# A change to a kernel

A Trainium2 kernel in raw Bass. Each change is traced through the code before it is run; then its result is given, and at the end why.

## The inputs

From the reference program:

~~~python
D_MODEL = 1024
BATCH = 1
SEQ = 256
DEPTH = 1
HEAD_DIM = 64
MOBA_HEADS = 8
DSA_HEADS = 8
N_HEADS = MOBA_HEADS + DSA_HEADS
MIX_WIDTH = N_HEADS * HEAD_DIM
MOBA_WIDTH = MOBA_HEADS * HEAD_DIM
DSA_WIDTH = DSA_HEADS * HEAD_DIM
MOBA_BLOCK = 256
MOBA_TOPK = 3
IDX_HEADS = 4
IDX_DIM = 64
DSA_TOPK_MAX = 256
N_BUCKETS = 32
MAX_DISTANCE = 4096
PEER_HEADS = 8
PEER_NKEYS = 128
PEER_EXPERTS = PEER_NKEYS * PEER_NKEYS
PEER_DKEY = 256
PEER_TOPK = 16
Q_CHUNK = 128
T_CHUNK = 128
EPS = 1e-6
PROJ_SIZES = (MOBA_WIDTH, MOBA_WIDTH, MOBA_WIDTH, DSA_WIDTH, DSA_WIDTH, DSA_WIDTH,
              IDX_HEADS * IDX_DIM, IDX_DIM, IDX_HEADS)
PROJ_WIDTH = 3 * MOBA_WIDTH + 3 * DSA_WIDTH + IDX_HEADS * IDX_DIM + IDX_DIM + IDX_HEADS
DEPTH_2 = 2
N_MIXERS = 2
ROPE_THETA = 10000.0
NORM_EPS = 1e-6
Q_BLOCK = 128
NSA_Q_HEADS = D_MODEL // HEAD_DIM
NSA_KV_HEADS = 4
NSA_GROUP = NSA_Q_HEADS // NSA_KV_HEADS
CMP_BLOCK = 32
CMP_STRIDE = 16
CMP_HIDDEN = 4 * HEAD_DIM
SEL_BLOCK = 64
def setup_inputs(seed=0):
    out = dict(first_inputs(seed))
    for name, value in second_inputs(seed + 1).items():
        if name != "x":
            out[name + "_2"] = value
    return out
def setup_inputs(seed=0):
    import zlib
    import numpy as np
    out = dict(_drawn_inputs(seed))
    spreads = {}
    factors = {'norm_attn': 7.068,
     'norm_ffn': 6.368,
     'norm_final': 7.559,
     'nsa_phi_b1_2': 44.17,
     'nsa_phi_b2_2': 41.144,
     'swa_sinks_2': 12.721,
     'ada_b_2': 3.611,
     'norm_g_2': 2.931,
     'nsa_cmp_pe_2': 4.271}
    for name, (base, spread) in spreads.items():
        noise = np.random.default_rng([zlib.crc32(name.encode()), seed]).standard_normal(out[name].shape)
        drawn = base * np.exp(spread * noise) if base else spread * noise
        out[name] = __import__('jax').numpy.asarray(drawn.astype(out[name].dtype))
    for name, factor in factors.items():
        out[name] = (out[name] * factor).astype(out[name].dtype)
    return out
~~~

## The kernel

This version passes the check below. Parts that the changes do not touch are left out, as marked.

~~~python
from contextlib import ExitStack
import numpy as np
import concourse.bass as bass
from concourse import mybir
F32 = mybir.dt.float32
F32R = mybir.dt.float32r
BF16 = mybir.dt.bfloat16
I32 = mybir.dt.int32
U32 = mybir.dt.uint32
ALU = mybir.AluOpType
ACT = mybir.ActivationFunctionType
AX = mybir.AxisListType.X
P = 128
D = 1024
DB = D // P
T = 256
TT = T // P
# ... lines 18 to 25 left out
HIGHS = 4
LEAD = 4
PEER_HEADS, NKEYS, TOPK = 8, 128, 16
# ... lines 29 to 42 left out
FIRST_CHUNK = {}
CHUNKS = 0
for _name, _n in STREAM:
    FIRST_CHUNK[_name] = CHUNKS
    CHUNKS += _n
LAST_OF_Y = [FIRST_CHUNK["out1"] + 7, FIRST_CHUNK["v"] + NKEYS - 1, FIRST_CHUNK["out2"] + 7, FIRST_CHUNK["mlp2"] + 63,
             FIRST_CHUNK["out3"] + 7, FIRST_CHUNK["mlp3"] + 63]
# ... lines 50 to 57 stand in the diff
SH1, SC1, G1, SH2, SC2, G2 = range(6)
ADA_VECS = 18
# ... lines 60 to 92 left out
    first = [16, 23, 32, 46, 64, 91, 128, 182]
# ... lines 94 to 100 left out
A_XN = 0
# ... lines 102 to 141 left out
A_RAW = 5120
# ... lines 143 to 152 left out
A_TURN = 18944
# ... lines 154 to 164 left out
A_SINK = 27624
A_NF = 27648
# ... lines 167 to 172 stand in the diff
A_ACC3 = {15: A_WIN, 16: A_WIN + D, 14: A_WIN + 2 * D, 17: A_WIN + 3 * D}
ADA_ORDER = [*range(5), 12, 13, 5, *A_ACC2, 15, 16, 14, 17]
ADA_ROWS = {0: A_Y, 1: A_ACC + 5 * D, 4: 6 * D}
ADA_BEFORE = dict(start=0, qk1=DB, mixer1=2 * DB, out1=3 * DB, wq=4 * DB, peer=6 * DB, layer2=7 * DB, mlp2=13 * DB)
def two_blocks(nc, a):
    ctx = ExitStack()
    with ctx:
        def sb(name, shape, dt=F32):
            return ctx.enter_context(nc.sbuf_tensor(name, shape, dt))
# ... lines 182 to 185 left out
        S = Sem()
# ... lines 187 to 201 left out
        HT = at("ht", "ht", [P, DB, T])
        HTL = at("ht_low", "ht", [P, DB, T], F32R)
        HTH = at("ht_high", "hth", [P, DB, T], F32R)
# ... lines 205 to 209 left out
        X = sb("X", [P, TT, D])
# ... lines 211 to 214 left out
        small = sb("small", [P, 80])
# ... lines 216 to 221 left out
        gate = sb("gate", [P, 4, DB])
        iw = sb("iw", [P, 2, 4])
        negmax = sb("negmax", [P, 2, 4])
        sums = sb("sums", [P, 2, 4])
# ... lines 226 to 231 stand in the diff
        pickT = sb("pickT", [P, 4, T])
        banks = ctx.enter_context(nc.psum_tensor("banks", [P, 8, 512], F32))
        bias_rows = nc.dram_tensor("bias_rows", (16, ROW_COLS), F32, kind="Internal")
        ident = const[:, C_IDENT:C_IDENT + P]
# ... lines 236 to 253 left out
        XN = A(A_XN, TT, D)
        ZN = A(A_Y2, TT, D)
        XN2 = A(A_HIDDEN, TT, D)
# ... lines 257 to 268 left out
        def y_wait(engine, n, t, hf):
            if t and hf:
                engine.wait_ge(S["chunk_used"], LAST_OF_Y[n] + 1)
# ... lines 272 to 278 left out
        def xt(n, b):
            return banks[:, xt_bank(n, b), (b % 2) * T:(b % 2 + 1) * T]
        SUM_BANK = {0: 5, 1: 5, 2: 7, 3: 5, 4: 5, 5: 7, 6: 3, 7: 6, 8: 7, 9: 7, 10: 6}
# ... lines 282 to 295 left out
        PR = A(A_P, 2, 4, T)
# ... lines 297 to 305 left out
        GA = arena[:, :].rearrange("p (j t) -> p j t", j=NKEYS)
        ROPE_POS, ROPE_ANG, ROPE_RND, COS, SIN = (onehot[:].rearrange("p s w q c -> p (s w q c)")[:, i * T:(i + 1) * T] for i in range(5))
        Q2 = A(A_Q, DB, T)
        RAW = A(A_RAW, 3, T)
        KD = A(A_KD, 8, T)
        KC, VC = A(A_KC, 2, T), A(A_VC, 2, T)
# ... lines 312 to 314 left out
        TURN = A(A_TURN, T)
# ... lines 316 to 318 left out
        PACKED = A(A_P, 2, 4, T)[:, :, 0, 0:P]
# ... lines 320 to 323 left out
        WIKH, WIKL = narrow[:, 0], narrow[:, 1]
        NARROW_T = A(A_SCORE, T)
        WGH, WGL = narrow[:, 0, :, 0:48], narrow[:, 1, :, 0:48]
        RELU = A(A_RELU, 2, T)
# ... lines 328 to 350 left out
        chunk = FIRST_CHUNK
        OUTS = {}
        n_out = 0
        for name, n in [("qk1", 18), ("wq", 16), ("u", NKEYS), ("nsa", 16), ("up2", 32), ("swa", 10), ("up3", 32)]:
# ... lines 355 to 360 stand in the diff
            sp.dma_start(cvec[:], a["cvec"]).then_inc(S["c_loaded"], 16)
            sp.dma_start(X[:], a["x"].rearrange("a (t p) d -> p (a t) d", p=P)).then_inc(S["x_loaded"], 16)
            def load_chunk(c, more=0):
                s = c % SLOTS
                sp.wait_ge(S["chunk_used"], more + (c - SLOTS + 1))
                src = a["stream"][c] if isinstance(more, int) else a["stream"][bass.ds(more + c, 1)].rearrange("o p n -> (o p) n")
                sp.dma_start(ring[:, s, :], src).then_inc(S[f"slot{s}"], 16)
            def load_ada(i, slots, used, chunk_of_ada, landed, more=0):
                if used is not None:
                    sp.wait_ge(S["ada_used"], more + used)
                src = a["ada"][chunk_of_ada] if isinstance(more, int) else \
                    a["ada"][bass.ds(more + chunk_of_ada, 1)].rearrange("o p n -> (o p) n")
                sp.dma_start(A(slots[i % 2], D), src).then_inc(S[f"{landed}{i % 2}"], 16)
            for c in range(2 * DB):
# ... lines 375 to 378 left out
                sp.dma_start(A(ADA_START[c % STARTS], D), a["ada"][k if kind == "row" else DB + k]).then_inc(S[f"ada1_slot{c % STARTS}"], 16)
# ... lines 380 to 395 left out
            def load_ada_att1(k):
                slot = k % len(ADA_ATT1)
                sp.dma_start(A(ADA_ATT1[slot], D), a["ada"][3 * DB + k]).then_inc(S[f"ada_att1_slot{slot}"], 16)
# ... lines 399 to 483 left out
            for t in range(TT):
                for hf in range(2):
                    sp.wait_ge(S["x_ready"], x_group(6, t, hf))
                    sp.dma_start(a["out"][0, t * P:(t + 1) * P, cols[hf]], X[:, t, cols[hf]]).then_inc(S["stored"], 16)
            sp.wait_ge(S["stored"], 16 * 2 * TT)
        @block.gpsimd
        def _(pool):
            def low(c, more=0):
                pool.wait_ge(S["high_ready"], more + (NTH_SPLIT[c] + 1))
                pool.tensor_tensor(WL[:, c % SLOTS, :], ring[:, c % SLOTS, :], WH[:, c % HIGHS, :], ALU.subtract)\
                    .then_inc(S["low_by_pool"], 1)
            def lows(lo, hi):
                rounds = (hi - lo) // SLOTS
                if rounds:
                    with pool.Fori(0, rounds) as r:
                        for s in range(SLOTS):
                            low(lo + s, r * SLOTS)
# ... lines 501 to 518 stand in the diff
                pe.wait_ge(S[f"slot{c % SLOTS}"], 16 * (c // SLOTS + 1))
            def arrived_split(c, more=0):
                if c in NTH_BY_DVE:
                    pe.wait_ge(S["low_by_dve"], more + (NTH_BY_DVE[c] + 1))
                else:
                    pe.wait_ge(S["low_by_pool"], more + (NTH_BY_POOL[c] + 1))
                return WH[:, c % HIGHS, :], WL[:, c % SLOTS, :]
            def passes(out, w, x, start, stop, **kw):
                (wh, wl), (xh, xl) = w, x
                pe.matmul(out, wh, xh, start=start, stop=False, **kw)
                pe.matmul(out, wh, xl, start=False, stop=False, **kw)
# ... lines 530 to 540 stand in the diff
                m.then_inc(S["chunk_used"], 1)
# ... lines 542 to 555 stand in the diff
                return HTH[:, k, tile[t]], HTL[:, k, tile[t]]
            def norm_transpose(n, between=lambda: None):
                for t in range(TT):
                    if t:
# ... lines 560 to 574 stand in the diff
            def ada_columns(accs, call):
                n = len(accs)
# ... lines 577 to 596 left out
            def ada_turned(n, call):
                pe.wait_ge(S["ada_rows_taken"], ROW_CALLS.index(call) + 1)
# ... lines 599 to 601 left out
            def deep(name, chunks, cols, per=1, ready=None, y=None, rows_after=(), bank=0):
                lead = LEAD if y is not None else 0
                for c in range(chunks - lead):
# ... lines 605 to 613 left out
                    m.then_inc(S["chunk_used"], 1)
# ... lines 615 to 636 left out
            def scores(s, keys, queries):
# ... lines 638 to 647 left out
                outs = [banks[:, 2 * (n % 2) + j % 2, (j // 2) * T:(j // 2) * T + w] for j in range(4)]
# ... lines 649 to 727 left out
            def bias_by_distance():
# ... lines 729 to 731 left out
                pe.wait_ge(S["const_loaded"], 16)
# ... lines 733 to 747 left out
            pe.wait_ge(S["ada_used"], ADA_BEFORE["qk1"])
            for b in range(DB):
                m = pe.matmul(banks[:, 5, 2 * b + 1:2 * b + 2], ACC1[:, 1, b * P:(b + 1) * P], ones[:, 0:1], start=True, stop=True)
            m.then_inc(S["ada_summed"], 1)
# ... lines 752 to 761 stand in the diff
            for t in range(TT):
                m = pe.transpose(banks[:, 5, t * P:t * P + 68], NARROW_T[0:68, tile[t]], ident[0:68, 0:68])
# ... lines 764 to 771 left out
            pe.wait_ge(S["out_taken"], OUTS["qk1"] + 18)
# ... lines 773 to 790 left out
            deep("out1", 8, D, ready=lambda k: y_ready(0, k), y=0, rows_after=[(0, 2)])
            def summed_1():
                pe.wait_ge(S["ada_used"], ADA_BEFORE["wq"])
# ... lines 794 to 805 stand in the diff
                    if t == 0 and hp % 8 == 0:
                        arrived(chunk["subkeys"] + hp // 8)
# ... lines 808 to 812 left out
                    if t == 1 and hp % 8 == 7:
                        m.then_inc(S["chunk_used"], 1)
                    elif hp % 4 == 3:
                        m.then_inc(S["sk_ready"], 1)
            u0, o0 = chunk["u"], OUTS["u"]
# ... lines 818 to 873 left out
            for t in range(TT):
                for j in range(NKEYS - LEAD, NKEYS):
# ... lines 876 to 878 left out
                    if t:
                        m.then_inc(S["chunk_used"], 1)
            def rope(units, u0, raw0, more):
                for i, (raw, kind, par) in enumerate(units):
                    u = u0 + i
                    pe.wait_ge(S["out_taken"], raw0 + raw + 1)
# ... lines 885 to 897 left out
            def roped_product(name, n, units, u0, norm, beside={}):
                by = {}
                for i, u in enumerate(units):
                    by.setdefault(u[0], []).append((i, u))
                def between(m):
                    for i, u in by.get(m - 1, []):
# ... lines 904 to 917 stand in the diff
                                   columns_of(w, hf * 512, 512), first, last)
                        if last and not (t and hf):
                            m.then_inc(S["y_part"], 1)
                    return m
                def down(c, j, first=False, more=0):
                    w = arrived_split(c, more * 2)
                    pe.wait_ge(S["hidden_ready"], more + (h0 + j + 1))
# ... lines 925 to 939 stand in the diff
                        w = arrived_split(c0 + 32 + j)
                        pe.wait_ge(S["hidden_ready"], h0 + j + 1)
                        m = down_tile(w, j, t, False, j == 31)
                        if t:
                            m.then_inc(S["chunk_used"], 1)
# ... lines 945 to 965 left out
            pe.wait_ge(S["out_taken"], OUTS["nsa"] + 16)
            deep("nsa_v", 4, 512, per=2, bank=6)
            def phi_hidden():
# ... lines 969 to 971 left out
                for q in range(4):
# ... lines 973 to 975 left out
                    for l in range(4):
                        for kv in range(2):
# ... lines 978 to 980 left out
                            if l == 3:
                                m.then_inc(S["chunk_used"], 1)
# ... lines 983 to 1018 left out
            deep("out2", 8, D, ready=lambda k: y_ready(8, k), y=2, rows_after=[(2, 2), (3, 3)])
            def summed_3(used, vecs, call):
                pe.wait_ge(S["ada_used"], used)
# ... lines 1022 to 1031 stand in the diff
                    m = pe.transpose(banks[:, 4, t * P:(t + 1) * P], TURN[:, tile[t]], ident)
                m.then_inc(S["values_turned"], 1)
            roped_product("swa", 10, ROPES3, ROPE2, 4, beside={2: turn_values})
            pe.wait_ge(S["vv_taken"], 3)
            attention(att3, lambda s, h: KD[:, h // 8, :], lambda s, h: Q2[:, h // 2, :],
                      lambda s, h, kt: VV[:, kt, (h // 8) * HD:(h // 8 + 1) * HD])
# ... lines 1038 to 1044 stand in the diff
            def square_sum(n, t):
                if n:
                    act.wait_ge(S["x_ready"], x_group(n - 1, t, 1))
                src = ZN[:, t, :] if n == 3 else X[:, t, :]
# ... lines 1049 to 1053 left out
                act.activation(small[:, 16 + 2 * n + t:17 + 2 * n + t], small[:, 2 * n + t:2 * n + t + 1], ACT.Sqrt,
                               scale=1.0 / D, bias=small[:, 14 + t:15 + t] if n == 3 else epsc[:]).then_inc(S["rms_ready"], 1)
            def x_squares(n, t):
                junk = XN[:, t, :] if n == 1 else SQUARES
                part, at = 72 + 2 * (n % 2) + t, 2 * n + t
                for hf in range(2):
                    act.wait_ge(S["x_ready"], x_group([0, 3, 4, 5][HALVED.index(n)], t, hf))
# ... lines 1061 to 1064 left out
                act.wait_ge(S["x_bias"], 2 * HALVED.index(n) + t + 1)
                act.activation(small[:, 16 + at:17 + at], small[:, at:at + 1], ACT.Sqrt,
                               scale=1.0 / D, bias=small[:, part + 4:part + 5]).then_inc(S["rms_ready"], 1)
            def y_squares(k, t):
                at = 2 * (k % 2) + t
                part, rest, bias, rms = (small[:, i + at:i + at + 1] for i in (48, 64, 68, 52))
# ... lines 1071 to 1073 left out
                act.activation(bias, part, ACT.Identity, scale=1.0 / D, bias=epsc[:]).then_inc(S["y_bias"], 1)
                y_wait(act, 2 + k, t, 1)
                act.activation(SQUARES[:, cols[1]], y_part(t, 1), ACT.Square, accum_out=rest).then_inc(S["y_sums"], 1)
                act.wait_ge(S["y_sums"], 4 * k + 2 * t + 2)
                act.wait_ge(S["y_bias"], 2 * k + t + 1)
                act.activation(rms, rest, ACT.Sqrt, scale=1.0 / D, bias=bias).then_inc(S["y_rms"], 1)
            def take_ada(n, call):
                act.wait_ge(S["ada_rows_ready"], ROW_CALLS.index(call) + 1)
# ... lines 1082 to 1086 left out
            def high(c, more=None):
                slot, n = f"slot{c % SLOTS}", 16 * (c // SLOTS + 1)
                act.wait_ge(S[slot], n if more is None else more * 16 + n)
                act.activation(WH[:, c % HIGHS, :], ring[:, c % SLOTS, :], ACT.Copy).then_inc(S["high_ready"], 1)
            def used(c, more=None, between=lambda: None):
                act.wait_ge(S["chunk_used"], c + 1 if more is None else more * SLOTS + (c + 1))
                between()
                if c + HIGHS in NTH_SPLIT:
                    high(c + HIGHS, more)
            def scaled(n):
# ... lines 1097 to 1117 stand in the diff
                act.wait_ge(S["negmax_ready"], n + 1)
                if n >= 2:
                    act.wait_ge(S["probs_transposed"], n - 1)
                for j in range(4):
                    bank, col = (j // 2, j % 2) if s["kind"] == "cmp" else (j % 2, j // 2)
                    dst = PACKED[:, n % 2, 32 * j:32 * j + w] if s["kind"] == "cmp" else PR[:, n % 2, j, 0:w]
# ... lines 1124 to 1130 left out
            def take_probs(s):
# ... lines 1132 to 1136 left out
                if s["kind"] == "cmp":
                    act.activation(PT[:, n % 2, 0, 0, :], banks[:, 4, 0:P], ACT.Copy).then_inc(S["pt_taken"], 1)
                else:
                    act.activation(PT[:, n % 2, :, 0:kts, :],
                                   banks[:, 4:6, :].rearrange("p b (j k c) -> p (b j) k c", j=2, k=2)[:, :, 0:kts, :],
                                   ACT.Copy).then_inc(S["pt_taken"], 1)
# ... lines 1143 to 1205 left out
            outs = banks[:, 4:6, :].rearrange("p a b -> p (a b)")[:, T:T + 4 * P]
            act.activation(outs, outs, ACT.Relu).then_inc(S["index_taken"], 1)
            act.wait_ge(S["index_ready"], 2)
            outs = banks[:, 6:8, :].rearrange("p a b -> p (a b)")
# ... lines 1210 to 1247 left out
            def experts(first, last):
                c0, o0 = chunk["u"], OUTS["u"]
# ... lines 1250 to 1301 left out
            def gated_high(j, more=0):
                src = GA[:, j, :] if isinstance(more, int) else GA[:, bass.ds(more + j, 1), :].rearrange("p o t -> p (o t)")
                act.activation(gated(j)[:, 0, :], src, ACT.Copy).then_inc(S["ga_high_ready"], 1)
# ... lines 1305 to 1307 left out
            act.wait_ge(S["out_taken"], OUTS["u"] + NKEYS)
# ... lines 1309 to 1336 left out
            for m in range(16):
                used(chunk["nsa"] + m)
                o = OUTS["nsa"] + m
                if m in (2, 3):
                    dst, scale = VC[:, m - 2, :], 1.0
                else:
# ... lines 1343 to 1349 stand in the diff
                if m == 5:
                    act.wait_ge(S["rope_done"], 2)
                    for kv, src in ((0, KC), (1, VC)):
                        if kv:
                            act.wait_ge(S["out_taken"], OUTS["nsa"] + 4)
# ... lines 1355 to 1363 left out
            for t in range(TT):
                act.activation(VV[:, t, :], banks[:, 6 + t, :], ACT.Copy).then_inc(S["vv_taken"], 1)
# ... lines 1366 to 1370 left out
            def beside_att2(i):
                if i == 2:
# ... lines 1373 to 1377 left out
                    for j in range(4):
                        rows = slice(32 * j, 32 * j + N_CMP)
                        act.activation(VCC[rows, :, j // 2, (j % 2) * HD:(j % 2 + 1) * HD],
                                       banks[rows, 7, T:2 * T].rearrange("p (g c) -> p g c", g=4), ACT.Copy).then_inc(S["cmp_taken"], 1)
                if i >= len(att2) - HIGHS:
                    used(chunk["phi"] + 8 + i - len(att2))
# ... lines 1384 to 1406 stand in the diff
                x_squares(4 + k, 0)
                used(first + 1)
# ... lines 1409 to 1420 left out
            for m in range(10):
                used(chunk["swa"] + m)
# ... lines 1423 to 1429 stand in the diff
                    act.activation(VV[:, :, 0:P], banks[:, 4, 0:T].rearrange("p (t c) -> p t c", t=2), ACT.Copy)\
                        .then_inc(S["vv_taken"], 1)
# ... lines 1432 to 1439 left out
        def _(dve):
# ... lines 1441 to 1459 left out
            def ada_piece(i, used, landed, slots, acc, layer, more=0, landed_more=0):
                dve.wait_ge(S[f"{landed}{i % 2}"], landed_more + 16 * (i // 2 + 1))
                dve.wait_ge(S["ada_used"], more + used)
# ... lines 1463 to 1471 left out
            def scale_column(n, norm_row):
                layer, kind = divmod(n, 2)
                v = 6 * layer + (SC2 if kind else SC1)
                dve.scalar_tensor_tensor(out=scl[:, n, :], in0=mod[:, v, :], scalar=1.0, in1=norms[:, norm_row, :],
                                         op0=ALU.add, op1=ALU.mult).then_inc(S["scl_ready"], 1)
            def normalise(k, t):
                dve.wait_ge(S["rms_ready"], rms_count(k, t))
# ... lines 1479 to 1487 stand in the diff
                dve.tensor_scalar(small[:, part + 4:part + 5], small[:, part:part + 1], 1.0 / D, EPS, ALU.mult, ALU.add)\
                    .then_inc(S["x_bias"], 1)
            def low(c, more=0):
                dve.wait_ge(S["high_ready"], more + (NTH_SPLIT[c] + 1))
                dve.tensor_tensor(WL[:, c % SLOTS, :], ring[:, c % SLOTS, :], WH[:, c % HIGHS, :], ALU.subtract)\
                    .then_inc(S["low_by_dve"], 1)
            def shift_banks(n):
# ... lines 1495 to 1513 stand in the diff
            def maxima(s):
                n, w = s["n"], width(s)
                dve.wait_ge(S["scores_ready"], n + 1)
                order = "p a (h c) -> p a h c" if s["kind"] == "cmp" else "p a (h c) -> p h a c"
                src = banks[:, 2 * (n % 2):2 * (n % 2) + 2, :].rearrange(order, h=2)[:, :, :, 0:w]
                if s["kind"] != "swa":
                    dve.tensor_reduce(negmax[:, n % 2, :], src, AX, ALU.max, negate=True).then_inc(S["negmax_ready"], 1)
# ... lines 1521 to 1523 left out
                dve.scalar_tensor_tensor(out=negmax[:, n % 2, :], in0=sink, scalar=-1.0, in1=negmax[:, n % 2, :],
                                         op0=ALU.mult, op1=ALU.min).then_inc(S["negmax_ready"], 1)
# ... lines 1526 to 1544 left out
            def y_low(s):
                dve.wait_ge(S["y_high_ready"], s["unit"] + 1)
                y = slice(2 * s["g"], 2 * s["g"] + 2), tile[s["t"]]
                dve.tensor_tensor(HTL[:, y[0], y[1]], banks[:, 6 + s["unit"] % 2, 0:T].rearrange("p (j c) -> p j c", j=2),
                                  HTH[:, y[0], y[1]], ALU.subtract).then_inc(S["y_low_ready"], 1)
# ... lines 1550 to 1570 left out
            link(dve.reciprocal(ctmp[:], ctmp[:]))
            dve.tensor_tensor(csilu[:], cvec[:], ctmp[:], ALU.mult).then_inc(S["csilu_ready"], 1)
# ... lines 1573 to 1578 stand in the diff
                    dve.wait_ge(S["rows_ready"], 1)
                    dve.tensor_tensor(A(A_R, ROW_COLS)[0:16, :], banks[0:16, 4, 0:ROW_COLS],
# ... lines 1581 to 1594 left out
            dve.tensor_copy(ident_b[:], ident).then_inc(S["bf16_ready"], 1)
# ... lines 1596 to 1603 left out
            for t in range(TT):
                src = banks[:, 5, t * P:t * P + 64]
# ... lines 1606 to 1612 left out
            for t in range(TT):
# ... lines 1614 to 1624 left out
                dve.tensor_scalar(sel_b[:, t, 0:w], sc, PICKED / 2, NEG, ALU.is_gt, ALU.mult).then_inc(S["sel_ready"], 1)
# ... lines 1626 to 1640 left out
            def residual1(k, t):
                dve.wait_ge(S["gate_rows_taken"], k + 1)
                for hf in range(2):
                    y_wait(dve, k, t, hf)
                    dve.tensor_tensor(y_part(t, hf), y_part(t, hf), gate_rows(k)[:, cols[hf]], ALU.mult).then_inc(S["y_gated1"], 1)
                for hf in range(2):
                    dve.wait_ge(S["y_gated1"], 4 * k + 2 * t + hf + 1)
                    dve.tensor_tensor(X[:, t, cols[hf]], y_part(t, hf), X[:, t, cols[hf]], ALU.add).then_inc(S["x_ready"], 1)
# ... lines 1649 to 1652 left out
            for t in range(TT):
                residual1(0, t)
                x_bias(1, t)
                if t == 0:
                    low(chunk["wq"])
# ... lines 1658 to 1667 stand in the diff
                dve.wait_ge(S["ada_used"], ADA_BEFORE["wq"] + k)
                add_ada(k % DB, A(ADA_WQ[slot], D), A(A_ACC_WQ[k // DB], D), 1)
# ... lines 1670 to 1684 left out
            for t in range(TT):
# ... lines 1686 to 1698 left out
                dve.tensor_tensor(tops[t], tops[t], posf, ALU.subtract).then_inc(S["top_shifted"], 1)
# ... lines 1700 to 1712 left out
            for i in range(3):
                for t in range(TT):
                    src = (tops[t] if i == 2 else picks[t][i]).rearrange("p a b -> p (a b)")
# ... lines 1716 to 1739 left out
                dve.tensor_tensor(g, banks[:, 6 + o % 2, 0:T], g, ALU.mult).then_inc(S["out_taken"], 1)
# ... lines 1741 to 1768 left out
            def gated_low(j, more=0):
                src = GA[:, j, :] if isinstance(more, int) else GA[:, bass.ds(more + j, 1), :].rearrange("p o t -> p (o t)")
# ... lines 1771 to 1841 left out
            def rope(units, u0, dst, only=None):
                for i, (raw, kind, par) in enumerate(units):
# ... lines 1844 to 1851 left out
                    dve.tensor_tensor(t1, x, COS, ALU.mult)
                    link(dve.tensor_tensor(t2, banks[:, u % 4, T:2 * T], SIN, ALU.mult))
# ... lines 1854 to 1860 stand in the diff
                dve.tensor_scalar(X[:, t, :], ZN[:, t, :], small[:, 32 + t:33 + t], None, ALU.mult)
            mod_columns([11], 6)
# ... lines 1863 to 1880 left out
            dve.tensor_scalar(GATE[:, 0, 0:48:3], GATE[:, 0, 0:48:3], valid[:, 0:1], None, ALU.mult).then_inc(S["gates2_ready"], 1)
# ... lines 1882 to 1891 left out
            def residual2(k, t):
# ... lines 1893 to 1901 left out
                for hf in range(2):
                    dve.wait_ge(S["y_gated"], 4 * k + 2 * t + hf + 1)
                    dve.scalar_tensor_tensor(out=X[:, t, cols[hf]], in0=(XN if k else XN2)[:, t, cols[hf]], scalar=r, in1=X[:, t, cols[hf]],
                                             op0=ALU.mult, op1=ALU.add).then_inc(S["x_ready"], 1)
            def branch_end(k, first):
                for t in range(TT):
                    residual2(k, t)
                    x_bias(4 + k, t)
                    if t == 0:
                        low(first)
                    norm(4 + k, t)
# ... lines 1913 to 1922 stand in the diff
                ada_piece(i, ADA_BEFORE["mlp2"] + i, "ada_mlp", ADA_LAYER3, acc, 1,
                          0 if r is None else r * DB, 0 if r is None else r * (16 * DB // 2))
            def hidden(name):
                c0, o0, base = chunk["mlp" + name], OUTS["up" + name], 32 * (int(name) - 2)
                def ada(j, r=None):
                    if name == "2":
                        ada_mlp(j + 4, r)
                def one(j, more=0):
                    s = j % 2
                    dve.wait_ge(S["out_taken"], more + (o0 + j + 1))
                    done = more + (base + j + 1)
                    dve.tensor_tensor(RELU[:, s, :], RELU[:, s, :], RELU[:, s, :], ALU.mult).then_inc(S["relu_squared"], 1)
                    dve.wait_ge(S["relu_squared"], done)
                    dve.tensor_copy(HIDH[:, j % HIDS, :], RELU[:, s, :]).then_inc(S["hidden_high"], 1)
# ... lines 1937 to 1957 stand in the diff
            dve.wait_ge(S["ada_summed"], 8)
            dve.tensor_tensor(mod[:, 8, :], banks[:, SUM_BANK[7], T:T + DB], ada_b[:, 8, :], ALU.add).then_inc(S["mod_ready"], 1)
# ... lines 1960 to 1984 left out
def kernel(**inputs):
# ... lines 1986 to 1988 left out
    def blocks(m):
        k, n = m.shape
        return m.reshape(k // D, DB, P, n // P, P).transpose(3, 0, 2, 1, 4).reshape(-1, P, D)
    def columns(m, *ranges):
# ... lines 1993 to 1999 stand in the diff
    stream = np.concatenate([
        blocks(columns(wi, (0, 1024), (1536, 2560), (3072, 3328))),
        columns(wi, (1024, 1536), (2560, 3072)).reshape(DB, P, D),
# ... lines 2003 to 2016 left out
    ada = np.concatenate([m.reshape(DB, P, 6, D).transpose(2, 0, 1, 3).reshape(48, P, D)
                          for m in (w["w_ada"][0], w["ada_w_2"][0], w["ada_w_2"][1])])
    ada = ada.reshape(ADA_VECS, DB, P, D)[ADA_ORDER].reshape(-1, P, D)
# ... lines 2020 to 2042 left out
~~~

## The check

Each version is built for the chip and then run in the instruction-level simulator with its race detector on. The run must end, and the outputs must be finite and agree with the reference within bounds. A version can fail by a data race, a semaphore race, a deadlock, NaN or inf, wrong values, a read of memory that it has not written, or a refusal by the build. The simulator fills memory that was never written with NaN and refuses most reads of bytes that still belong to an earlier tile.

## Change 1, to the kernel above

~~~diff
--- before.py
+++ after.py
@@ -50,8 +50,9 @@
 WHOLE = [FIRST_CHUNK[name] + i for name in ("subkeys", "phi") for i in range(dict(STREAM)[name])]
 SPLIT = [c for c in range(CHUNKS) if c not in WHOLE]
 NTH_SPLIT = {c: i for i, c in enumerate(SPLIT)}
-BY_DVE = [FIRST_CHUNK[name] + i for name, first, n in [("qk1", 0, 2), ("wq", 0, 16), ("v", HIGHS, NKEYS + 2), ("out2", 0, HIGHS), ("mlp2", 0, 64 + 2),
-                                                    ("mlp3", 0, 64)] for i in range(first, n)]
+BY_DVE = [FIRST_CHUNK[name] + i for name, first, n in [("qk1", 0, 2), ("wq", 0, 1), ("wq", 3, 16), ("v", HIGHS, NKEYS + 1), ("out2", 0, HIGHS),
+                                                    ("mlp2", 0, 1), ("mlp2", 3, 64 + 1), ("mlp3", 0, 1), ("mlp3", 3, 64)]
+          for i in range(first, n)]
 BY_POOL = [c for c in SPLIT if c not in BY_DVE]
 NTH_BY_DVE = {c: i for i, c in enumerate(BY_DVE)}
 NTH_BY_POOL = {c: i for i, c in enumerate(BY_POOL)}
@@ -167,6 +168,9 @@
 A_HIDDEN = 8192
 A_HIDDEN_LOW = 9216
 HIDS = 4
+BLOCK_ORDER = [0, 1, 2, 3, 7, 4, 5, 6]
+DVE_BLOCKS = [0, 7]
+ACT_BLOCKS = [b for b in range(DB) if b not in DVE_BLOCKS]
 A_RELU = 16384
 ADA_LAYER3 = [A_NF + D, A_NF + 2 * D]
 A_ACC2 = {v: i * D for i, v in enumerate([8, 9, 10, 6, 7, 11])}
@@ -226,6 +230,7 @@
         rsum = sb("rsum", [P, 2, 4])
         dsink = sb("dsink", [P, 2, 4])
         epsc = sb("epsc", [P, 1])
+        rdiag = sb("rdiag", [P, TT, P])
         ones_row = sb("ones_row", [1, 60])
         one_of = sb("one_of", [P, 12])
         valid = sb("valid", [P, 4])
@@ -355,6 +360,9 @@
             OUTS[name] = n_out
             n_out += n
         ROPE2, ROPE3 = len(ROPES2), len(ROPES3)
+        PAIRED = [OUTS[name] for name in ("wq", "nsa", "up2", "swa", "up3")]
+        def out_home(n):
+            return banks[:, 2 if n in PAIRED else 6 + n % 2, 0:T]
         block = ctx.enter_context(nc.Block())
         @block.sync
         def _(sp):
@@ -501,18 +509,23 @@
                 for c in range(lo + rounds * SLOTS, hi):
                     low(c)
             def split_done(n):
-                pool.wait_ge(S["ht_by_dve"], 12 * (n + 1))
+                pool.wait_ge(S["ht_low"], DB * (n + 1))
             pool.wait_ge(S["low_by_dve"], 2)
             lows(2, chunk["wq"])
+            lows(chunk["wq"] + 1, chunk["wq"] + 3)
             split_done(1)
             lows(chunk["u"], chunk["v"])
             lows(chunk["v"], chunk["v"] + HIGHS)
+            low(chunk["nsa"] + 1)
             split_done(2)
             lows(chunk["nsa"] + 2, chunk["phi"])
             pool.memset(A(A_VCC, D + 4 * 2 * N_CMP), 0.0).then_inc(S["cmp_zeroed"], 1)
             lows(chunk["out2"] + HIGHS, chunk["mlp2"])
+            lows(chunk["mlp2"] + 1, chunk["mlp2"] + 3)
+            low(chunk["swa"] + 1)
             split_done(4)
             lows(chunk["swa"] + 2, chunk["mlp3"])
+            lows(chunk["mlp3"] + 1, chunk["mlp3"] + 3)
         @block.tensor
         def _(pe):
             def arrived(c):
@@ -530,11 +543,9 @@
                 return pe.matmul(out, wl, xh, start=False, stop=stop, **kw)
             def columns_of(w, lo, n):
                 return w[0][:, lo:lo + n], w[1][:, lo:lo + n]
-            def chunk_blocks(c, out, rhs, more=0, ready=None, middle=None):
+            def chunk_blocks(c, out, rhs, more=0, middle=None):
                 w = arrived_split(c, more)
                 for k in range(DB):
-                    if ready:
-                        ready(k)
                     if middle and k == DB // 2:
                         middle()
                     m = passes(out, columns_of(w, k * P, P), rhs(k), k == 0, k == DB - 1)
@@ -542,14 +553,29 @@
             def out_bank(n, more=None):
                 if more is None:
                     if n >= 2:
-                        pe.wait_ge(S["out_taken"], n - 1)
+                        pe.wait_ge(S["out_taken"], n - 2 if n - 2 in PAIRED else n - 1)
                 else:
                     pe.wait_ge(S["out_taken"], more + (n - 1))
-                return banks[:, 6 + n % 2, 0:T]
-            def product(name, n, rhs, ready, between=lambda m: None):
-                for m in range(n):
-                    chunk_blocks(chunk[name] + m, out_bank(OUTS[name] + m), rhs, ready=None if m else ready)
-                    between(m)
+                return out_home(n)
+            def first_pair(c, o, norm):
+                ws = [arrived_split(c + i) for i in range(2)]
+                outs = [out_bank(o + i) for i in range(2)]
+                for i, k in enumerate(BLOCK_ORDER):
+                    wait_high(norm, k)
+                    for (wh, wl), out in zip(ws, outs):
+                        pe.matmul(out, wh[:, k * P:(k + 1) * P], HTH[:, k, :], start=i == 0, stop=False)
+                        pe.matmul(out, wl[:, k * P:(k + 1) * P], HTH[:, k, :], start=False, stop=False)
+                    pe.wait_ge(S["ht_low"], DB * norm + i + 1)
+                    for (wh, wl), out in zip(ws, outs):
+                        m = pe.matmul(out, wh[:, k * P:(k + 1) * P], HTL[:, k, :], start=False, stop=i == DB - 1)
+                        if i == DB - 1:
+                            m.then_inc(S["chunk_used"], 1)
+            def product(name, n, rhs, norm, between=lambda m: None):
+                first_pair(chunk[name], OUTS[name], norm)
+                for m in range(2, n):
+                    chunk_blocks(chunk[name] + m, out_bank(OUTS[name] + m), rhs)
+                    for i in range(m + 1) if m == 2 else [m]:
+                        between(i)
             def h_rhs(k):
                 return HTH[:, k, :], HTL[:, k, :]
             def h_tile(k, t):
@@ -560,15 +586,17 @@
                         between()
                     pe.wait_ge(S["xn_ready"], TT * n + t + 1)
                     for b in range(DB):
-                        m = pe.transpose(xt(n, b)[:, tile[t]],
-                                         (XN2 if n in (2, 3) else XN)[:, t, b * P:(b + 1) * P], ident)
+                        m = pe.matmul(xt(n, b)[:, tile[t]], (ZN if n == 2 else X)[:, t, b * P:(b + 1) * P], rdiag[:, t, :],
+                                      start=True, stop=True)
                         if t == TT - 1 and b % 2:
                             m.then_inc(S["xt_ready"], 1)
             def y_ready(units, k):
                 pe.wait_ge(S["y_low_ready"], units + 2 * (k // 2) + 2)
-            def h_ready(n, k):
-                pe.wait_ge(S["hth_by_act"], 6 * n + min(k + 1, 6))
-                pe.wait_ge(S["ht_by_dve"], 12 * n + 5 + k)
+            def wait_high(n, k):
+                if k in DVE_BLOCKS:
+                    pe.wait_ge(S["hth_by_dve"], 2 * n + DVE_BLOCKS.index(k) + 1)
+                else:
+                    pe.wait_ge(S["hth_by_act"], 6 * n + ACT_BLOCKS.index(k) + 1)
             def keep_busy(n, bank):
                 for _ in range(n):
                     pe.matmul(banks[:, bank, :], ident_b[:], const[:, 0:T].bitcast(BF16), start=True, stop=True)
@@ -752,10 +780,11 @@
             pe.wait_ge(S["rows_taken"], 1)
             w = arrived_split(chunk["qk1"])
             out = out_bank(OUTS["qk1"])
-            for k in range(DB):
-                h_ready(0, k)
-                passes(out, columns_of(w, k * P, P), h_rhs(k), k == 0, k == DB - 1)
-                m = passes(banks[0:68, 4, 0:T], (WIKH[:, k, :], WIKL[:, k, :]), h_rhs(k), k == 0, k == DB - 1)
+            for i, k in enumerate(BLOCK_ORDER):
+                wait_high(0, k)
+                pe.wait_ge(S["ht_low"], i + 1)
+                passes(out, columns_of(w, k * P, P), h_rhs(k), i == 0, i == DB - 1)
+                m = passes(banks[0:68, 4, 0:T], (WIKH[:, k, :], WIKL[:, k, :]), h_rhs(k), i == 0, i == DB - 1)
             m.then_inc(S["chunk_used"], 1)
             chunk_blocks(chunk["qk1"] + 1, out_bank(OUTS["qk1"] + 1), h_rhs)
             pe.wait_ge(S["narrow_taken"], 1)
@@ -794,12 +823,12 @@
                 ada_columns([ACC1[:, v, :] for v in range(3, 5)], 2)
             pe.wait_ge(S["gate_rows_taken"], 1)
             norm_transpose(1, summed_1)
-            keep_busy(6, 13 - SUM_BANK[2])
+            keep_busy(2, 13 - SUM_BANK[2])
             def summed_wq(m):
                 if m == 13:
                     pe.wait_ge(S["ada_used"], ADA_BEFORE["peer"])
                     ada_columns([A(first, D) for first in A_ACC_WQ], 3)
-            product("wq", 16, h_rhs, lambda k: h_ready(1, k), summed_wq)
+            product("wq", 16, h_rhs, 1, summed_wq)
             pe.wait_ge(S["out_taken"], OUTS["wq"] + 16)
             for t in range(TT):
                 for hp in range(16):
@@ -904,14 +933,14 @@
                         rope([u], u0 + i, OUTS[name], 0)
                     if m in beside:
                         beside[m]()
-                product(name, n, h_rhs, lambda k: h_ready(norm, k), between)
+                product(name, n, h_rhs, norm, between)
                 for m in (n - 1,):
                     for i, u in by.get(m, []):
                         rope([u], u0 + i, OUTS[name], 0)
             def mlp(name, norm):
                 c0, o0, h0 = chunk["mlp" + name], OUTS["up" + name], 32 * (int(name) - 2)
-                def up(c, n, more=None, ready=None):
-                    chunk_blocks(c, out_bank(n, more), h_rhs, more=0 if more is None else more * 2, ready=ready)
+                def up(c, n, more=None):
+                    chunk_blocks(c, out_bank(n, more), h_rhs, more=0 if more is None else more * 2)
                 def down_tile(w, j, t, first, last):
                     for hf in range(2):
                         m = passes(y_part(t, hf), (HIDH[:, j % HIDS, tile[t]], HIDL[:, j % HIDS, tile[t]]),
@@ -925,15 +954,15 @@
                     for t in range(TT):
                         m = down_tile(w, j, t, first, False)
                     m.then_inc(S["chunk_used"], 1)
-                up(c0, o0, ready=lambda k: h_ready(norm, k))
+                first_pair(c0, o0, norm)
                 for j in range(4):
-                    up(c0 + 1 + 2 * j, o0 + 1 + j)
-                    down(c0 + 2 + 2 * j, j, first=j == 0)
+                    up(c0 + 2 + 2 * j, o0 + 2 + j)
+                    down(c0 + 3 + 2 * j, j, first=j == 0)
                 with pe.Fori(0, 6) as r:
                     for j in range(4, 8):
-                        up(c0 + 1 + 2 * j, o0 + 1 + j, more=r * 4)
-                        down(c0 + 2 + 2 * j, j, more=r * 4)
-                for j in range(29, 32):
+                        up(c0 + 2 + 2 * j, o0 + 2 + j, more=r * 4)
+                        down(c0 + 3 + 2 * j, j, more=r * 4)
+                for j in range(30, 32):
                     up(c0 + 28 + j, o0 + j)
                 for t in range(TT):
                     for j in range(32 - LEAD, 32):
@@ -1022,10 +1051,10 @@
                 ada_columns([A(A_ACC3[v], D) for v in vecs], call)
             pe.wait_ge(S["gate_rows_taken"], 4)
             norm_transpose(3, lambda: ada_columns([A(A_ACC2[v], D) for v in (9, 10)], 8))
-            keep_busy(6, 13 - SUM_BANK[8])
+            keep_busy(2, 13 - SUM_BANK[8])
             mlp("2", 3)
             norm_transpose(4, lambda: summed_3(ADA_BEFORE["mlp2"] + 4 * DB, (14, 17), 9))
-            keep_busy(6, 13 - SUM_BANK[9])
+            keep_busy(2, 13 - SUM_BANK[9])
             def turn_values():
                 pe.wait_ge(S["out_taken"], OUTS["swa"] + 2)
                 for t in range(TT):
@@ -1038,7 +1067,7 @@
             deep("out3", 8, D, ready=lambda k: y_ready(16, k), y=4, rows_after=[(4, 2), (5, 3)])
             pe.wait_ge(S["gate_rows_taken"], 6)
             norm_transpose(5, lambda: summed_3(ADA_BEFORE["mlp2"] + 4 * DB, (15, 16), 10))
-            keep_busy(6, 13 - SUM_BANK[10])
+            keep_busy(2, 13 - SUM_BANK[10])
             mlp("3", 5)
         @block.scalar
         def _(act):
@@ -1097,21 +1126,21 @@
                 layer, kind = divmod(n, 2)
                 act.wait_ge(S["scl_ready"], n + 1)
                 v = 6 * layer + (SH2 if kind else SH1)
-                def take_high(b):
-                    act.wait_ge(S["ht_by_act"], 6 * n + b + 1)
+                def take_high(i):
+                    b = ACT_BLOCKS[i]
+                    act.wait_ge(S["ht_by_act"], 6 * n + i + 1)
                     act.activation(HTH[:, b, :], HT[:, b, :], ACT.Copy).then_inc(S["hth_by_act"], 1)
-                for b in range(6):
+                for i, b in enumerate(ACT_BLOCKS):
                     act.wait_ge(S["xt_ready"], DB // 2 * n + b // 2 + 1)
                     act.activation(HT[:, b, :], xt(n, b), ACT.Identity,
                                    scale=scl[:, n, b:b + 1], bias=mod[:, v, b:b + 1]).then_inc(S["ht_by_act"], 1)
-                    if b:
-                        take_high(b - 1)
+                    if i:
+                        take_high(i - 1)
                 take_high(5)
             def take(name, n, dst, func=ACT.Copy, scale=lambda m: 1.0, between=lambda m: None):
                 for m in range(n):
                     used(chunk[name] + m)
-                    o = OUTS[name] + m
-                    act.activation(dst(m), banks[:, 6 + o % 2, 0:T], func, scale=scale(m)).then_inc(S["out_taken"], 1)
+                    act.activation(dst(m), out_home(OUTS[name] + m), func, scale=scale(m)).then_inc(S["out_taken"], 1)
                     between(m)
             def exps(s):
                 n, w = s["n"], width(s)
@@ -1343,7 +1372,7 @@
                     dst, scale = RAW[:, m % 3, :], 0.125 if 4 <= m < 12 else 1.0
                     if m >= 3 and m - 3 in last_unit:
                         act.wait_ge(S["rope_done"], last_unit[m - 3] + 1)
-                act.activation(dst, banks[:, 6 + o % 2, 0:T], ACT.Copy, scale=scale).then_inc(S["out_taken"], 1)
+                act.activation(dst, out_home(o), ACT.Copy, scale=scale).then_inc(S["out_taken"], 1)
                 if m == 14:
                     act.wait_ge(S["gate_products"], 1)
                     act.activation(TURN[0:48, :], banks[0:48, 4, 0:T], ACT.Copy).then_inc(S["gate_turning"], 1)
@@ -1384,23 +1413,24 @@
             attention(att2, take_hidden, beside_att2)
             def hidden(name):
                 c0, o0, base = chunk["mlp" + name], OUTS["up" + name], 32 * (int(name) - 2)
-                def take_relu(c, j, more=None):
-                    used(c, more)
+                def relu(j, more=None):
                     if more is not None:
                         act.wait_ge(S["hidden_ready"], more * 4 + (base + j - 1))
                     elif j >= 2:
                         act.wait_ge(S["hidden_ready"], base + j - 1)
-                    act.activation(RELU[:, j % 2, :], banks[:, 6 + (o0 + j) % 2, 0:T], ACT.Relu).then_inc(S["out_taken"], 1)
-                take_relu(c0, 0)
+                    act.activation(RELU[:, j % 2, :], out_home(o0 + j) if j < 2 else banks[:, 6 + (o0 + j) % 2, 0:T], ACT.Relu)\
+                        .then_inc(S["out_taken"], 1)
+                for j in range(2):
+                    used(c0 + j, None, lambda: relu(j))
                 for j in range(4):
-                    take_relu(c0 + 1 + 2 * j, j + 1)
-                    used(c0 + 2 + 2 * j)
+                    used(c0 + 2 + 2 * j, None, lambda: relu(j + 2))
+                    used(c0 + 3 + 2 * j)
                 with act.Fori(1, 7) as r:
                     for j in range(4):
-                        take_relu(c0 + 1 + 2 * j, j + 1, r)
-                        used(c0 + 2 + 2 * j, r)
-                for j in range(29, 32):
-                    take_relu(c0 + 28 + j, j)
+                        used(c0 + 2 + 2 * j, r, lambda: relu(j + 2, r))
+                        used(c0 + 3 + 2 * j, r)
+                for j in range(30, 32):
+                    used(c0 + 28 + j, None, lambda: relu(j))
             def branch_end(k, first):
                 y_squares(k, 0)
                 used(first)
@@ -1423,7 +1453,7 @@
                 o = OUTS["swa"] + m
                 if m >= 3 and m - 3 in last_unit:
                     act.wait_ge(S["rope_done"], last_unit[m - 3] + 1)
-                act.activation(TURN if m == 1 else RAW[:, m % 3, :], banks[:, 6 + o % 2, 0:T], ACT.Copy, scale=0.125 if m > 1 else 1.0)\
+                act.activation(TURN if m == 1 else RAW[:, m % 3, :], out_home(o), ACT.Copy, scale=0.125 if m > 1 else 1.0)\
                     .then_inc(S["out_taken"], 1)
                 if m == 3:
                     act.wait_ge(S["values_turned"], 1)
@@ -1479,9 +1509,7 @@
                 link(dve.reciprocal(small[:, 32 + t:33 + t], small[:, 16 + 2 * k + t:17 + 2 * k + t]))
             def norm(k, t):
                 normalise(k, t)
-                dst, src = XN2 if k in (3, 4) else XN, ZN if k == 3 else X
-                dve.tensor_scalar(dst[:, t, :], src[:, t, :], small[:, 32 + t:33 + t], None, ALU.mult)\
-                    .then_inc(S["xn_ready"], 1)
+                dve.tensor_scalar(rdiag[:, t, :], ident, small[:, 32 + t:33 + t], None, ALU.mult).then_inc(S["xn_ready"], 1)
             def x_bias(n, t):
                 part = 72 + 2 * (n % 2) + t
                 dve.wait_ge(S["act_sums"], SQUARED[n] + 2 * t + 1)
@@ -1495,19 +1523,31 @@
                 layer, kind = divmod(n, 2)
                 v = 6 * layer + (SH2 if kind else SH1)
                 dve.wait_ge(S["scl_ready"], n + 1)
-                for b in (6, 7):
+                def block(b):
                     dve.wait_ge(S["xt_ready"], DB // 2 * n + b // 2 + 1)
                     dve.tensor_scalar(HT[:, b, :], xt(n, b), scl[:, n, b:b + 1],
                                       mod[:, v, b:b + 1], ALU.mult, ALU.add).then_inc(S["ht_by_dve"], 1)
-                for b in (6, 7):
-                    dve.wait_ge(S["ht_by_dve"], 12 * n + b - 5)
-                    dve.tensor_copy(HTH[:, b, :], HT[:, b, :]).then_inc(S["ht_by_dve"], 1)
-                for b in range(DB):
-                    if b < 6:
-                        dve.wait_ge(S["hth_by_act"], 6 * n + b + 1)
+                def high(b):
+                    i = 2 * n + DVE_BLOCKS.index(b) + 1
+                    dve.wait_ge(S["ht_by_dve"], i)
+                    dve.tensor_copy(HTH[:, b, :], HT[:, b, :]).then_inc(S["hth_by_dve"], 1)
+                def rest(b):
+                    if b in DVE_BLOCKS:
+                        dve.wait_ge(S["hth_by_dve"], 2 * n + DVE_BLOCKS.index(b) + 1)
                     else:
-                        dve.wait_ge(S["ht_by_dve"], 12 * n + 4)
-                    dve.tensor_tensor(HTL[:, b, :], HT[:, b, :], HTH[:, b, :], ALU.subtract).then_inc(S["ht_by_dve"], 1)
+                        dve.wait_ge(S["hth_by_act"], 6 * n + ACT_BLOCKS.index(b) + 1)
+                    dve.tensor_tensor(HTL[:, b, :], HT[:, b, :], HTH[:, b, :], ALU.subtract).then_inc(S["ht_low"], 1)
+                block(0)
+                high(0)
+                rest(0)
+                block(7)
+                rest(1)
+                high(7)
+                rest(2)
+                rest(3)
+                rest(7)
+                for b in (4, 5, 6):
+                    rest(b)
             def split_narrow(w, wh, wl):
                 link(dve.tensor_copy(wh, w))
                 dve.tensor_tensor(wl, w, wh, ALU.subtract).then_inc(S["narrow_split"], 1)
@@ -1573,6 +1613,7 @@
             dve.wait_ge(S["csilu_ready"], 1)
             for k in range(DB):
                 if k == 2:
+                    dve.wait_ge(S["const_loaded"], 16)
                     for t in range(TT):
                         norm(0, t)
                 if k == 5:
@@ -1658,10 +1699,9 @@
                 norm(1, t)
             mod_columns([3, 4], 2)
             scale_column(1, 1)
-            low(chunk["wq"] + 1)
             shift_banks(1)
             for k in range(2 * DB):
-                if k + 2 < 16:
+                if 0 < k < 14:
                     low(chunk["wq"] + k + 2)
                 slot = k % len(ADA_WQ)
                 dve.wait_ge(S[f"ada_wq_slot{slot}"], 16 * (k // len(ADA_WQ) + 1))
@@ -1854,7 +1894,6 @@
                     dve.tensor_tensor(dst(i), t1, t2, ALU.add).then_inc(S["rope_done"], 1)
             mod_columns([6, 7], 5)
             scale_column(2, branch_row(2))
-            low(chunk["nsa"] + 1)
             shift_banks(2)
             for t in range(TT):
                 normalise(2, t)
@@ -1913,10 +1952,9 @@
                 mod_columns([[9, 10], [14, 17], [15, 16]][k], 8 + k)
                 if k != 1:
                     scale_column([3, None, 5][k], branch_row([3, None, 5][k]))
-                low(first + 1)
                 shift_banks(3 + k)
                 if k != 1:
-                    low(first + 2)
+                    low(first + 3)
             def ada_mlp(i, r=None):
                 first = A_ACC3[15] + i // DB * D
                 acc = A(first, D) if r is None else arena[:, bass.ds(r * D + first, D)]
@@ -1937,21 +1975,26 @@
                     dve.wait_ge(S["hidden_high"], done)
                     dve.tensor_tensor(HIDL[:, j % HIDS, :], RELU[:, s, :], HIDH[:, j % HIDS, :], ALU.subtract)\
                         .then_inc(S["hidden_ready"], 1)
-                for j in range(4):
+                for j in range(2):
                     one(j)
+                    low(c0 + j + 4)
+                    ada(j)
+                for j in range(2, 4):
+                    one(j)
+                    low(c0 + 2 * j + 2)
                     low(c0 + 2 * j + 3)
-                    low(c0 + 2 * j + 4)
                     ada(j)
                 with dve.Fori(0, 3) as r:
                     for j in range(4, 12):
                         one(j, r * 8)
+                        low(c0 + 2 * j + 2, r * 16)
                         low(c0 + 2 * j + 3, r * 16)
-                        low(c0 + 2 * j + 4, r * 16)
                         ada(j, r)
-                one(28)
-                low(c0 + 59)
-                low(c0 + 60)
-                for j in range(29, 32):
+                for j in (28, 29):
+                    one(j)
+                    low(c0 + 2 * j + 2)
+                    low(c0 + 2 * j + 3)
+                for j in (30, 31):
                     one(j)
                     low(c0 + 32 + j)
             low(chunk["out2"] + 2)
@@ -1993,7 +2036,7 @@
         return np.concatenate([m[:, lo:hi] for lo, hi in ranges], axis=1)
     def up_and_down(up, down):
         ups, downs = blocks(up), down.reshape(-1, P, D)
-        return np.concatenate([ups[:1], np.stack([ups[1:29], downs[:28]], axis=1).reshape(-1, P, D), ups[29:], downs[28:]])
+        return np.concatenate([ups[:2], np.stack([ups[2:30], downs[:28]], axis=1).reshape(-1, P, D), ups[30:], downs[28:]])
     def by_partition(m, *shape):
         return np.ascontiguousarray(np.moveaxis(m.reshape(*shape, P), -1, 0))
     wi, ni, si = w["w_in"][0], w["nsa_w_in_2"][0], w["swa_w_in_2"][0]
~~~

### Trace

1. The hunks in order.
   - `BY_DVE`: `wq+1,2`, `nsa+1`, `mlp2+1,2`, `swa+1`, `mlp3+1,2` move to Pool.
   - `BLOCK_ORDER`, `DVE_BLOCKS`, `ACT_BLOCKS` are new.
   - `rdiag` [128, 2, 128] F32, 1 KiB per partition.
   - `PAIRED`, `out_home`: the first output of five products goes to bank 2.
   - Pool: new `low` calls; `split_done` counts `ht_low`.
   - PE: `first_pair`, `product`, `norm_transpose` as a matmul with `rdiag`, `wait_high`, shorter `keep_busy`, shifted mlp order.
   - ACT: `scaled` over blocks 1 to 6, `out_home`, `relu`.
   - DVE: `norm` writes `rdiag`; `shift_banks` takes blocks 0 and 7; `const_loaded` wait; moved `low` calls.
   - Host: `up_and_down` starts with two ups.

2. Does the matmul equal normalise plus transpose? The output is `X.T @ rdiag`, with out[f, tok] = X[tok, f] * r[tok]. Both operands are F32 in SBUF and the output is in PSUM. Each write is its own start/stop group, so clearing the bank's bits harms nothing. `norm` reads `ident`, and the added `dve.wait_ge(S["const_loaded"], 16)` precedes the first use. The scalar column is written under `link` in `normalise`.

3. Is the source right for each norm? The old `norm` had `ZN if k == 3 else X`, and its XN2 destinations k = 3, 4 matched transposes n = 2, 3. So k = 3 is n = 2, agreeing with `ZN if n == 2 else X`.

4. Can X or ZN change under PE's reads? For n = 2 the X rewrite reads ZN and comes after `shift_banks(2)`, which waits for all four `xt_ready` counts. ZN therefore already had to survive past the transposes, and PE does not read X there. Elsewhere X changes only in the next residual, behind products PE issues later. `residual` on t=1 does not touch X[:, 0]. The next `rdiag` write also follows a `shift_banks`.

5. Is the first read of X ordered with its writer? PE waits `xn_ready`; `normalise` waits `rms_ready`, and ACT's square passes wait `x_ready` for n > 0. The input load's wait is left out.

6. `shift_banks` counts. `block(0)`, `block(7)` give `ht_by_dve` 2n+1, 2n+2, and `high` waits exactly those. `high` gives `hth_by_dve` 2n+1, 2n+2, matching `wait_high`. ACT's order 1..6 gives `hth_by_act` 6n+1..6n+6, matching `ACT_BLOCKS.index(b)`. `rest` runs 0,1,2,3,7,4,5,6, the same as `BLOCK_ORDER`, so PE's `DB * norm + i + 1` names the right block. HT and HTL share bytes; each in-place subtraction waits for the copy that read HT. `rest(1)` waits on ACT's block 1 copy, which needs only transposes and `scl_ready`, so no cycle forms.

7. Do ACT and DVE now share xt banks? `xt` places b at `(b % 2) * T`, two blocks per bank. With the natural pairing, DVE's block 0 sits beside ACT's block 1, and 7 beside 6. Both start on the same `xt_ready` count, with nothing ordering the two reads. The Trainium skill's PSUM page says ScalarE and VectorE reads of one bank and quadrant collide on silicon, reads against reads included. Neither access is a write and the columns are disjoint, so no value depends on order. `xt_bank` is left out. Whether the detector reports two reads is not shown; this stays a real risk.

8. Is bank 2 free at `first_pair`? If xt used bank 2, PE would overwrite blocks ACT still reads. `xt_bank` and `y_part` are left out. If bank 2 holds a y tile of t=1, its DVE read precedes `xn_ready` for t=1, which PE awaits. Nothing printed puts xt there for n ≥ 1. Open, with no printed conflict.

9. Bank 7 or 6 is also opened earlier by the pair's second output. OUTS are 0, 18, 34, 162, 178, 210, 220: all paired starts are even, so the second goes to bank 7. `SUM_BANK` 2, 5, 8, 9 is 7. DVE's `mod_columns` precedes `shift_banks`, whose `hth_by_dve` PE awaits. The sums are read first.

10. Output reuse. Output o+2 waits for `out_taken` o only; its bank 6 was not used by o or o+1. Output o+3 waits for o+2, so bank 7 is taken. In mlp, `down` j=0 waits `hidden_ready` h0+1, after ACT has read bank 2. Rope writes wait `out_taken` at least o+1, which also frees bank 2.

11. Delayed `between`. After chunk 2 the calls 0, 1, 2 run. ACT at m=3 may wait for rope of raw 0, already issued by PE. `turn_values` waits for two outputs, and ACT's m=0, 1 do not wait for it. No cycle.

12. Low counts. wq: `low(wq)`, then k=1..13 gives 3..15, and Pool does 1, 2. mlp: 0, then 3 after the shift (mlp2 and mlp3), j=0: 4, j=1: 5, j=2: 6,7, j=3: 8,9. The loop gives 10..25 plus 16r, up to 57; then 58..61, 62, 63. Pool's ascending list matches its calls. `nsa+0` and `swa+0` remain with DVE.

13. mlp stream. Host: ups 0,1; pairs at 2..57; ups 30,31 at 58,59; downs 28..31 at 60..63. PE: static pairs 2..9, loop 10..17 plus 8r up to 57, tail `c0+28+j` = 58,59. ACT: 0,1, 2..9, r=6 reaches 57, tail 58,59. All agree.

14. Could mlp starve? `low(c0+2j+3)` needs ACT's high after chunk c0+2j-1; `one(j)` needs up chunk c0+2j-2. At j=2: chunks 3 and 2, and chunk 3 needs only hidden 0 and its own low. Middle trip j=10: chunks 19 and 18; PE's chunk 22 then waits for `one(10)`. HIDH slot reuse: up j at c0+2j-2 follows down j-4 at c0+2j-5; for j=31, 59 after 57. Closed.

15. Space: 1 KiB more; the total cannot be formed from the printed lines. Left-out users of `ht_by_dve` would matter, and none is printed with the old factor 12.

16. No printed line yields a failure. The riskiest new accesses are the shared xt-bank reads of step 7 and bank 2 in step 8. The first is read against read, with values intact. The second has no printed conflicting reader, and PE's wait on `xn_ready` orders a y tile there. The forecast is a pass, with a bank conflict as the leading alternative.

Verdict before the run: it passes the check (chance of passing: 72 in 100).

### Result

The version failed with a data race.

~~~text
PsumBankConflict: PSUM bank conflict (core 0): DVE READ(banks) and the earlier Activation READ(banks) both use PSUM bank 0, partitions 0-31, and nothing orders them: the earlier instruction is Activation instruction #18 and engine DVE is only synchronized with Activation instructions through #15.
Prior Instruction I-7967 : ACT Activation wait:S[xt_ready]>=1 out=[dt.float32@ht_56_set+256:[[2048, 128], [1, 256]]] in=[dt.float32@banks_set+256:[[4096, 128], [1, 256]], dt.float32@mod_set+1:[[144, 128], [1, 1]], dt.float32@scl_set+1:[[48, 128], [1, 1]], 0] func=ActivationFunctionType.Identity  update:S[ht_by_act]++1
Current Instruction I-11179 : DVE TensorScalarPtr wait:S[xt_ready]>=1 out=[dt.float32@ht_56_set:[[2048, 128], [1, 256]]] in=[dt.float32@banks_set:[[4096, 128], [1, 256]], dt.float32@scl_set:[[48, 128], [1, 1]], dt.float32@mod_set:[[144, 128], [1, 1]]] op0=AluOpType.mult reverse0=False op1=AluOpType.add reverse1=False apply_transpose=False is_tensor_scalar_addr=False is_scalar_tensor_tensor=False is_tensor_tensor_scan=False negate_second_output=False  update:S[ht_by_dve]++1
~~~

## Trying a fix

Step 7 named this fault: DVE `block(0)` and ACT's block 1, its instruction #18, read PSUM bank 0 after the same `xt_ready>=1`, while DVE is synchronized with ACT only through #15. Blocks 7 and 6 repeat the slip. ACT must wait for DVE's read; DVE already reads first without needing ACT.

~~~diff
--- before.py
+++ after.py
@@ -1132,4 +1132,6 @@
                     act.activation(HTH[:, b, :], HT[:, b, :], ACT.Copy).then_inc(S["hth_by_act"], 1)
                 for i, b in enumerate(ACT_BLOCKS):
+                    if b ^ 1 in DVE_BLOCKS:
+                        act.wait_ge(S["ht_by_dve"], 2 * n + DVE_BLOCKS.index(b ^ 1) + 1)
                     act.wait_ge(S["xt_ready"], DB // 2 * n + b // 2 + 1)
                     act.activation(HT[:, b, :], xt(n, b), ACT.Identity,
~~~

A pass is expected. ACT's blocks 1 and 6 now wait for `ht_by_dve` 2n+1 and 2n+2, the counts of `block(0)` and `block(7)`. Both precede `rest(1)`, DVE's first wait on ACT inside `shift_banks`, so no cycle forms there. `high(0)` waits for the first count before `block(7)` adds the second. The leading risk is a later fault hidden by this early stop, above all bank 2 against the left-out `xt_bank`. Chance of passing: 72 in 100.

The patched version passed the check.

The run confirms that the two waits put ACT's blocks 1 and 6 behind DVE's 0 and 7, and that bank 2 hides no second fault that the check reports; the patched version was not run on a chip. The patch cures the fault. Before it nothing put DVE's read first, and a wait in either direction would order the pair, so the "must" above is too strong. The patch gives up an overlap: ACT's first block now waits for `block(0)`, so its whole series comes after that read. Another place is `DVE_BLOCKS`, split along bank pairs. The pair 7 and 6 was not tested alone, and that it shares a bank rests on `xt_bank`, which is left out.

## Why change 1 failed

The Trainium skill's PSUM page decides the case: any two different engines on one bank and quadrant at the same time collide, reads against reads included, whichever columns they touch. The check refuses two such accesses that nothing orders.

Before the change DVE had blocks 6 and 7 and ACT had 0 to 5, so each bank had one reader engine and needed no wait between the two.

On trn2 such an overlap raises `PSUM_COLLISION` and mostly corrupts the reads, so a run on the chip can end with an error and wrong values whenever the two coincide.

The trace in hindsight. Step 7 found the exact pair, "DVE's block 0 sits beside ACT's block 1, and 7 beside 6", and the missing order, then failed in the judgement. "Neither access is a write and the columns are disjoint, so no value depends on order" is false for PSUM: the page it had just cited says that colliding readers mostly get wrong data, at disjoint columns too. "Whether the detector reports two reads is not shown" was true of the printed text; the result shows that the check counts such a bank conflict as a data race.



Step 16's "No printed line yields a failure" contradicts step 7 and ranks a missing order below a pass, and its "read against read, with values intact" repeats step 7's error. Step 8's doubt about bank 2 did not come true: the patched version keeps `out_home` and bank 2 unchanged and passes.

To carry over. When PSUM accesses are redistributed among TensorE, ScalarE and VectorE, check that each bank and quadrant stays with one engine or that a wait orders the two. Accesses by two different engines to disjoint columns in the same bank and quadrant still conflict when nothing orders them, two reads included.
